# A change to a kernel

A Trainium2 kernel in Tile for eight cores. Each change is traced through the code before it is run; then its result is given, and at the end why.

## The inputs

From the reference program:

~~~python
D_MODEL = 1024
BATCH = 1
SEQ = 512
DEPTH = 2
EPS = 1e-6
N_BRANCH = 3
BRANCH_W = 1024
W_A = BRANCH_W
LRU_BLOCKS = 4
LRU_BLOCK = W_A // LRU_BLOCKS
CONV_W = 4
LRU_C = 8.0
W_B = BRANCH_W
RWKV_HEAD = 64
RWKV_HEADS = W_B // RWKV_HEAD
DECAY_LORA = 64
ICLR_LORA = 64
RWKV_GN_EPS = 64e-5
W_C = BRANCH_W
RET_HEADS = 4
RET_HEAD = W_C // RET_HEADS
RET_CHUNK = 128
ROPE_BASE = 10000.0
RET_GN_EPS = 1e-5
B_COLS = 4 * W_B + DECAY_LORA + ICLR_LORA
C_COLS = 4 * W_C
OFF_GA = W_A
OFF_B = 2 * W_A
OFF_C = OFF_B + B_COLS
OFF_M = OFF_C + C_COLS
N_IN = OFF_M + N_BRANCH * D_MODEL
kernel_name = "hybrid_rglru_rwkv7_retention_gated_merge"
_drawn_inputs = setup_float32
def setup_float32(seed: int = 0) -> dict:
    key = jax.random.key(0)
    ks = jax.random.split(key, 22)
    f32 = jnp.float32
    nrm = lambda k, shp: jax.random.normal(k, shp, f32)
    a_c = jax.random.uniform(ks[8], (DEPTH, W_A), f32, 0.9, 0.999)
    a_base = a_c ** (1.0 / LRU_C)
    return {
        "x": nrm(ks[0], (BATCH, SEQ, D_MODEL)),
        "norm_w": 1.0 + 0.02 * nrm(ks[1], (DEPTH, D_MODEL)),
        "w_in": nrm(ks[2], (DEPTH, D_MODEL, N_IN)) * D_MODEL ** -0.5,
        "b_merge": 0.02 * nrm(ks[3], (DEPTH, N_BRANCH * D_MODEL)),
        "conv_w": nrm(ks[4], (DEPTH, CONV_W, W_A)) * CONV_W ** -0.5,
        "conv_b": 0.02 * nrm(ks[5], (DEPTH, W_A)),
        "lru_gate_w": nrm(ks[6], (DEPTH, 2, LRU_BLOCKS, LRU_BLOCK, LRU_BLOCK)) * LRU_BLOCK ** -0.5,
        "lru_gate_b": 0.02 * nrm(ks[7], (DEPTH, 2, W_A)),
        "lru_lambda": jnp.log(a_base) - jnp.log1p(-a_base),
        "shift_mu": jax.random.uniform(ks[9], (DEPTH, B_COLS), f32),
        "decay_w0": jax.random.uniform(ks[10], (DEPTH, W_B), f32, -6.0, -1.0),
        "decay_w2": nrm(ks[11], (DEPTH, DECAY_LORA, W_B)) * 0.5 * DECAY_LORA ** -0.5,
        "iclr_a0": 0.1 * nrm(ks[12], (DEPTH, W_B)),
        "iclr_a2": nrm(ks[13], (DEPTH, ICLR_LORA, W_B)) * ICLR_LORA ** -0.5,
        "k_k": 0.85 + 0.05 * nrm(ks[14], (DEPTH, W_B)),
        "k_a": 1.0 + 0.05 * nrm(ks[15], (DEPTH, W_B)),
        "r_k": 0.1 * nrm(ks[16], (DEPTH, RWKV_HEADS, RWKV_HEAD)),
        "lnx_w": 1.0 + 0.02 * nrm(ks[17], (DEPTH, W_B)),
        "lnx_b": 0.02 * nrm(ks[18], (DEPTH, W_B)),
        "w_branch": nrm(ks[19], (DEPTH, N_BRANCH, BRANCH_W, D_MODEL)) * BRANCH_W ** -0.5,
        "w_out": nrm(ks[20], (DEPTH, D_MODEL, D_MODEL)) * D_MODEL ** -0.5,
        "final_norm_w": 1.0 + 0.02 * nrm(ks[21], (D_MODEL,)),
    }
def setup_float32(seed=0):
    import zlib
    import numpy as np
    out = dict(_drawn_inputs(seed))
    spreads = {}
    factors = {'b_merge': 8.0,
     'lru_gate_b': 41.992,
     'decay_w2': 6.686,
     'iclr_a0': 4.282,
     'k_k': 3.674,
     'k_a': 2.769,
     'lnx_w': 8.0,
     'lnx_b': 7.979,
     'final_norm_w': 7.553}
    for name, (base, spread) in spreads.items():
        noise = np.random.default_rng([zlib.crc32(name.encode()), seed]).standard_normal(out[name].shape)
        drawn = base * np.exp(spread * noise) if base else spread * noise
        out[name] = __import__('jax').numpy.asarray(drawn.astype(out[name].dtype))
    for name, factor in factors.items():
        out[name] = (out[name] * factor).astype(out[name].dtype)
    return out
def setup_inputs():
    return {k: jnp.asarray(v).astype(jnp.bfloat16) for k, v in setup_float32(0).items()}
~~~

## The kernel

This version passes the check below. Parts that the changes do not touch are left out, as marked.

~~~python
import math
import numpy as np
import ml_dtypes
import concourse.bass as bass
from concourse import mybir
BF = mybir.dt.bfloat16
F32 = mybir.dt.float32
I32 = mybir.dt.int32
A = mybir.ActivationFunctionType
O = mybir.AluOpType
ALL = ("core_a", "core_b", "hbm")
GROUPS = [list(range(8))]
D = 1024
L = 2
DB = {"hh", "S", "U0", "U1", "T0", "T1", "KR", "kh", "bb", "p_v", "p_r", "kp2", "EL", "em2", "PC", "p_k", "An", "tg", "thm0", "thm1", "thm2", "rkp", "sc", "kkn", "Vt", "tmB", "tmH", "W1", "W2", "G", "Nn", "QT", "yb"}
NSEG = 2
T = 512 // NSEG
RT = T // 8
NT = T // 128
NU = 2 * NT
OFF_GA = 1024
OFF_B = 2048
OFF_C = OFF_B + 4224
OFF_M = OFF_C + 4096
DECAY_C = math.exp(-0.5)
WARM = 0.85
MAGIC = 0x5F3759DF
RSQ = (0.37525164, -1.25159851, 1.8763477)
def input_shard_spec():
    last = (None, ALL)
    return {
        "lru_gate_w": (None, None, ("core_a", "core_b"), None, "hbm"),
        "lru_gate_b": (None, None, ALL),
        "lru_lambda": last,
        "decay_w0": last,
        "decay_w2": (None, None, ALL),
        "iclr_a0": last,
        "iclr_a2": (None, None, ALL),
        "k_k": last,
        "k_a": last,
        "r_k": (None, ALL, None),
        "lnx_w": last,
        "lnx_b": last,
        "w_branch": (None, None, None, ALL),
    }
def _consts():
# ... lines 47 to 53 left out
    def add(name, arr):
        nonlocal off
        cols[name] = (off, arr.shape[1])
        parts.append(arr.astype(np.float32))
        off += arr.shape[1]
    add("ident", np.eye(128))
    blk = (j // 64 == i // 64).astype(np.float32)
    add("blk", blk)
# ... lines 62 to 86 left out
class _Plan:
    def __init__(self):
        self.clk = dict(v=0.0, s=0.0, g=0.0, p=0.0, d=0.0)
        self.ready = {}
        self.used = {}
        self.psum = {}
        self.free = {}
        self.freed = {}
        self.defer = False
        self.tab = "e"
    @staticmethod
    def key(ap):
        return ap.tensor.name
    def at(self, *aps):
        return max([0.0] + [self.ready.get(self.key(a), 0.0) for a in aps])
    def put(self, ap, t):
        self.ready[self.key(ap)] = t
    @staticmethod
    def size(ap):
        return int(np.prod(ap.shape)) * (2 if ap.dtype == BF else 4)
    def start(self, op):
        t = max(self.clk[op.eng], self.at(*op.ins))
        k = self.key(op.out)
        return max(t, self.used.get(k, 0.0), self.ready.get(k, 0.0) - 0.1 if op.eng != "p" else 0.0)
# ... lines 111 to 117 left out
        self.clk[op.eng] = t1
# ... lines 119 to 133 left out
        plan = self
# ... lines 135 to 163 left out
def kernel(tc, ins, outs):
# ... lines 165 to 172 left out
    plan = _Plan()
# ... lines 174 to 177 left out
    with es:
        wp = es.enter_context(tc.sbuf_pool(name="wp", bufs=1))
        kp = es.enter_context(tc.sbuf_pool(name="kp", bufs=1))
# ... lines 181 to 183 left out
        PB = {"f": 4, "rw": 4}
        for t_, n_ in PB.items():
            plan.free[t_] = n_
            plan.freed[t_] = [0.0] * n_
        def ptile(tag, shape=None, dt=F32):
            return ps_.tile(shape or [128, 512], dt, name=tag, tag=tag, bufs=PB[tag])
        def gtile(tag, shape, dt, reads):
            while not plan.free[tag]:
                yield None
            plan.free[tag] -= 1
            t = ptile(tag, shape, dt)
            plan.psum[plan.key(t[:])] = (tag, reads)
            plan.used[plan.key(t[:])] = plan.freed[tag].pop(0)
            return t
        def big(shape=None, dt=F32, reads=1):
            return gtile("f", shape, dt, reads)
        def sm(shape=None, dt=F32, reads=1):
            return gtile("rw", shape, dt, reads)
        def rt(shape=None, dt=F32, reads=1):
            return gtile("f", shape, dt, reads)
        def ro(shape=None, dt=F32, reads=1):
            return gtile("f", shape, dt, reads)
        def wk(name, shape=None, dt=BF, bufs=None):
            kw = {"bufs": bufs if bufs is not None else (2 if name in DB or name[:2] in ("sa", "xa") else 1)}
            return sp.tile(shape or [128, T], dt, name=name, tag=name, **kw)
        def dma(o, i, eng=None):
            if eng is None:
                plan.clk["d"] = max(plan.clk["d"], 2.0) + (0.78 if o.shape[-1] >= 256 else 1.46) * int(np.prod(o.shape)) / 131072
                plan.ready[plan.key(o)] = plan.clk["d"] + 2
            return (eng or nc.sync).dma_start(out=o, in_=i)
        xr = kp.tile([RT * NSEG, D], BF, name="xr", tag="xr")
        for sg in range(NSEG):
            dma(xr[sg * RT:(sg + 1) * RT, :], ins["x"][0, bass.ds(pid * RT + sg * T, RT), :])
        cst = kp.tile([128, cst_np.shape[1]], BF, name="cst")
        nc.scalar.dma_start(out=cst[:, 0:514], in_=cst_d[:, 0:514])
        def C(name):
            o, n = ccol[name]
            return cst[:, o:o + n]
        pnw = kp.tile([24, 128], BF, name="pnw")
        dma(pnw[0:16, :], ins["norm_w"][:, :].rearrange("l (k p) -> (l k) p", p=128), nc.scalar)
        dma(pnw[16:24, :], ins["final_norm_w"][:].rearrange("(k p) -> k p", p=128), nc.scalar)
        prm = kp.tile([128, 128], BF, name="prm")
# ... lines 226 to 228 left out
        pspec = []
        def addp(name, src, n=1, lay=True):
            nonlocal row
            if lay:
                for l in range(L):
                    pcol["%s%d" % (name, l)] = row + l * n
            else:
                pcol[name] = row
            tot = n * L if lay else n
            pspec.append((row, tot, src))
            row += tot
# ... lines 240 to 261 left out
        W = []
        rmask = kp.tile([128, 512], BF, name="rmask")
        pend = []
        def hold(o, i_):
            pend.append((o, i_))
        def flush(n=None, dep=None):
            n = len(pend) if n is None else n
            for _ in range(min(n, len(pend))):
                o, i_ = pend.pop(0)
                if dep is not None:
                    plan.clk["d"] = max(plan.clk["d"], plan.clk["p"])
                d_ = dma(o, i_)
                if dep is not None:
                    tc.add_manual_dep(d_.ins, dep.ins.name, mybir.DependencyInfo(mybir.DependencyClass.Sync, mybir.DependencyReason.DATA), reason="pace loads")
        def early(l):
            d = {}
            wv = ins["w_in"][l].rearrange("(k p) n -> p k n", p=128)
            def ld(name, width, src, l=l):
                t = wp.tile([128, 8, width], BF, name="%s%d" % (name, l))
                hold(t[:], src)
                return t
# ... lines 283 to 287 left out
            t = wp.tile([128, 128], BF, name="w2a2%d" % l)
# ... lines 289 to 297 left out
            t = wp.tile([128, 2, 2, 128], BF, name="gw%d" % l)
# ... lines 299 to 303 left out
        def mid(l):
            d = W[l]
            wv = ins["w_in"][l].rearrange("(k p) n -> p k n", p=128)
            def ld2(name, width, src):
                t = wp.tile([128, 8, width], BF, name=name, tag=name)
                hold(t[:], src)
                return t
            d["rq"] = ld2("rq", 256, wv[:, :, bass.ds(OFF_C + half * 256, 256)])
            d["rk"] = ld2("rk", 256, wv[:, :, bass.ds(OFF_C + 1024 + half * 256, 256)])
            t = wp.tile([128, 8, 256], BF, name="rv", tag="rv")
            hold(t[:, :, 0:128], wv[:, :, bass.ds(OFF_C + 2048 + pid * 128, 128)])
            hold(t[:, :, 128:256], wv[:, :, bass.ds(OFF_C + 2048 + mate * 128, 128)])
            d["rv"] = t
            d["ga"] = ld2("ga", 128, wv[:, :, bass.ds(OFF_GA + pid * 128, 128)])
            d["xm"] = ld2("xm", 128, wv[:, :, bass.ds(mate * 128, 128)])
            d["xo"] = ld2("xo", 128, wv[:, :, bass.ds(pid * 128, 128)])
            d["rg"] = ld2("rg", 128, wv[:, :, bass.ds(OFF_C + 3072 + pid * 128, 128)])
        def gates(l):
            d = W[l]
            wv = ins["w_in"][l].rearrange("(k p) n -> p k n", p=128)
            d["pm"] = []
            for n in range(3):
                t = wp.tile([128, 8, 128], BF, name="pm%d" % n, tag="pm%d" % n)
                hold(t[:], wv[:, :, bass.ds(OFF_M + n * 1024 + pid * 128, 128)])
                d["pm"].append(t)
        def late(l):
            d = W[l]
            wv = ins["w_in"][l].rearrange("(k p) n -> p k n", p=128)
            t = wp.tile([128, 24, 128], BF, name="wb", tag="wb")
            for n in (2, 0, 1):
                hold(t[:, n * 8:n * 8 + 8, :], ins["w_branch"][l, n].rearrange("(k p) c -> p k c", p=128))
            d["wb"] = t
            t = wp.tile([128, 8, 1024], BF, name="wo", tag="wo")
            wov = ins["w_out"][l].rearrange("(k p) c -> p k c", p=128)
            for k in range(0, 8, 2):
                hold(t[:, k:k + 2, :], wov[:, k:k + 2, :])
            d["wo"] = t
        early(0)
        mid(0)
        gates(0)
        late(0)
        flush(2)
        for i_, (r0, n, src) in enumerate(pspec):
            dma(prm[r0:r0 + n, :], src, (nc.gpsimd, nc.sync)[i_ % 2])
        flush(3)
        def bc(ap, shape):
            return ap.to_broadcast(shape)
        def rsqrt(x, n, scale, add, mx, name, out_dt=BF, rep=0):
            xx = wk(name + "x", [128, n], F32)
            if mx is not None:
                yield v.tensor_scalar(xx[:], x, scale, mx, O.mult, O.max)
            else:
                yield v.tensor_scalar(xx[:], x, scale, add, O.mult, O.add)
            y = wk(name + "y", [128, n], F32)
            t_ = wk(name + "t", [128, n], F32)
            yield v.tensor_scalar(y[:].bitcast(I32), xx[:].bitcast(I32), -0.5, float(MAGIC), O.mult, O.add)
            yield v.tensor_tensor(t_[:], y[:], y[:], O.mult)
            yield v.tensor_tensor(t_[:], t_[:], xx[:], O.mult)
            yield v.tensor_scalar(xx[:], t_[:], RSQ[0], RSQ[1], O.mult, O.add)
            yield v.tensor_tensor(xx[:], xx[:], t_[:], O.mult)
            o = wk(name + "o", [128, n] if not rep else [128, n, rep], out_dt)
            if rep:
                yield v.scalar_tensor_tensor(o[:], xx[:].unsqueeze(2).to_broadcast([128, n, rep]), RSQ[2], y[:].unsqueeze(2).to_broadcast([128, n, rep]), O.add, O.mult)
            else:
                yield v.scalar_tensor_tensor(o[:], xx[:], RSQ[2], y[:], O.add, O.mult)
            return o
        def allgather(dst, src, pat):
            cc, recv = opened[0], opened[1].pop(0)
            inc = cc.remote_dma_broadcast_einops(dst, src, remote_sem=recv, **pat)
            cc.wait_inc(recv, inc, acquire=[dst])
            d0 = max(plan.clk["d"], plan.at(src) + 0.5)
            plan.clk["d"] = d0 + 1.456 * plan.size(src) * (1 if "rearrange" in pat else 8) / 524288
            plan.put(dst, plan.clk["d"] + (1.0 if "rearrange" in pat else 0.6))
        opened = [None, []]
        def opencc(outs_):
            @contextmanager
            def f():
                with tc.collective(replica_groups=GROUPS, shared_outs=outs_, sems=len(outs_)) as cc:
                    opened[0], opened[1] = cc, list(cc.sems)
                    yield
            return f()
        def norm_rows(sg):
            xs = xT[:, :, sg * RT:(sg + 1) * RT]
            sq = wk("rsq", [128, 8, RT])
            yield v.tensor_tensor(sq[:], xs, xs, O.mult)
            pp = yield from ro([128, RT])
            for k in range(8):
                yield pe.matmul(pp[:], lhsT=C("ones"), rhs=sq[:, k, :], start=(k == 0), stop=(k == 7))
            rs = yield from rsqrt(pp[:], RT, 1.0 / D, 1e-6, None, "rn", F32)
            tmp = wk("rtmp", [128, 8, RT], F32)
            yield v.tensor_tensor(tmp[:], xs, bc(rs[:].unsqueeze(1), [128, 8, RT]), O.mult)
            return tmp
        last = [None]
        def new_h():
            return gp.tile([128, 8, 8, RT], BF, name="hT", tag="hT", bufs=3)
        lastw = [None]
        def new_wl():
            return gp.tile([128, 8, RT], F32, name="wlT", tag="wlT", bufs=3)
        def ensure(wt):
            while any(plan.key(o_) == plan.key(wt[:]) for o_, _ in pend):
                flush(1, pmm[0])
        def send_h(l, sg, hT, wlT):
            tmp = yield from norm_rows(sg)
            hm = gp.tile([128, 8, RT], BF, name="hm", tag="hm")
            c0 = 8 * l
            yield v.tensor_tensor(hm[:], tmp[:], bc(PN[:, c0:c0 + 8].unsqueeze(2), [128, 8, RT]), O.mult)
            allgather(hT[:], hm[:], dict(repeat="R p k t -> S p k R t"))
            ensure(W[l]["wl"])
# ... lines 412 to 420 left out
        def stage(l, sg):
# ... lines 422 to 427 left out
            def turn(name):
                while fq is not None and name not in fq:
                    yield None
            def after(*names):
                while fp is not None and not set(names) <= fp:
                    yield None
            def sends():
                while owner[0] != (l, sg):
                    yield None
# ... lines 437 to 442 left out
            def proj(wt, lo=0, al=None, reads=1):
                ensure(wt)
                p = yield from (al or big)([128, T], reads=reads)
                for k in range(8):
                    mm = yield pe.matmul(p[:], lhsT=wt[:, k, lo:lo + 128], rhs=hT[:, k, :, :].rearrange("p r t -> p (r t)"), start=(k == 0), stop=(k == 7))
                return p
            def shift(name, p, mu, omu):
                a = wk("sa", [128, T + 1], F32, bufs=3)
                hal = kp.tile([128, 1], F32, name="hal_%s%d" % (name, l)) if first else cy["hal" + name]
# ... lines 452 to 454 left out
                else:
                    yield v.tensor_copy(a[:, 0:1], hal[:])
                yield s.activation(a[:, 1:T + 1], p[:], A.Copy, scale=mu)
                o = wk("p_" + name)
                yield v.scalar_tensor_tensor(o[:], p[:], omu, a[:, 0:T], O.mult, O.add)
                if sg < NSEG - 1:
                    yield v.tensor_copy(hal[:], a[:, T:T + 1])
                return o
            def psh(nm, key, j):
                return (yield from shift(nm, (yield from proj(w[key], 0, sm if nm != "g" else None, 2)), pc("mu", l, j), px("omu", l, j)))
            def spread(rn_, heads, al=sm):
                pb = yield from al([128, T])
                for tt in range(NT):
                    if heads == 2:
                        lh = rn_[:, tt * 2:tt * 2 + 2, :].rearrange("p h c -> p (h c)")
                    else:
                        lh = bc(rn_[:, tt:tt + 1], [128, 128])
                    yield pe.matmul(pb[:, tt * 128:(tt + 1) * 128], lhsT=lh, rhs=C("ident"), start=True, stop=True)
                return pb
            def got(nm):
                while nm not in bx:
                    yield None
                return bx[nm]
            def th_p():
                yield from turn("p")
                bx["kx"] = yield from psh("k", "k", 1)
                bx["rx"] = yield from psh("r", "r", 0)
                bx["vx"] = yield from psh("v", "v", 2)
                fl.add("p")
            def th_d():
                yield from turn("front")
                wla = yield from shift("wl", WL[l, sg][:].rearrange("p r t -> p (r t)"), pc("muL", l), px("omuL", l))
                tw = wk("tw", [64, T])
                yield s.activation(tw[:], wla[0:64, :], A.Tanh)
                ensure(w["w2a2"])
                z = yield from sm([128, T])
                yield pe.matmul(z[:], lhsT=w["w2a2"][0:64, :], rhs=tw[:], start=True, stop=True)
                za = yield from sm([128, T])
                yield pe.matmul(za[:], lhsT=w["w2a2"][64:128, :], rhs=wla[64:128, :], start=True, stop=True)
                thd = wk("thd", None, F32)
                yield s.activation(thd[:], z[:], A.Tanh, scale=0.5, bias=px("hw0", l))
                thA = wk("thA")
                yield s.activation(thA[:], za[:], A.Tanh, scale=0.5, bias=px("ha0", l))
                ldc = wk("ldc", None, F32)
                yield v.tensor_scalar(ldc[:], thd[:], -0.5 * DECAY_C, -0.5 * DECAY_C, O.mult, O.add)
                Lc = wk("Lc", None, F32)
                yield v.tensor_tensor_scan(Lc[:], C("rst"), ldc[:], 0.0, O.mult, O.add)
                EL = wk("EL", [128, NT, 130], BF)
# ... lines 503 to 505 left out
                em2 = wk("em2")
                yield s.activation(em2[:], Lc[:], A.Exp, scale=-1.0, bias=cbias[:, 0:1])
                PC = wk("PC", [128, NT], F32)
                yield s.activation(PC[:], Lc3[:, :, 127], A.Exp)
                bx["dec"] = EL, em2, PC, thA
            def th_x():
# ... lines 512 to 517 left out
                for tt in range(NT):
                    ts_ = slice(tt * 128, tt * 128 + 128)
                    yield pe.transpose(ptr[:, 0, tt, :], bb[:, ts_], C("ident"))
                    yield pe.transpose(ptr[:, 1, tt, :], kh[:, ts_], C("ident"))
                    yield pe.transpose(ptr[:, 2, tt, :], KR[:, tt, 0, :], C("ident"))
                yield s.copy(tmB[:], ptr[:, 0])
                yield s.copy(tmH[:], ptr[:, 1])
# ... lines 525 to 528 left out
                for tt in range(NT):
                    yield pe.matmul(pv[:, tt, :], lhsT=vx[:, tt * 128:tt * 128 + 128], rhs=C("center"), start=True, stop=True)
                Vt = wk("Vt", [128, NT, 128])
                yield s.copy(Vt[:], pv[:])
                sc = yield from got("sc")
                px1 = yield from sm([128, 2, NT, 64])
                for h in range(2):
                    for tt in range(NT):
                        yield pe.matmul(px1[:, h, tt, :], lhsT=sc[:, h * NT + tt, 2, :], rhs=Vt[:, tt, 64 * h:64 * h + 64], start=True, stop=True)
                yield v.tensor_copy(Rr[:, :, :, 64:128], px1[:])
                bx["tm"] = tmB, tmH, Vt, Rr
            def th_b():
# ... lines 541 to 546 left out
                pbn = yield from sm([128, T])
                yield pe.matmul(pbn[:], lhsT=RKM[l][:], rhs=rkp[:], start=True, stop=True)
                bon = wk("bon")
                yield v.tensor_tensor(bon[:], pbn[:], vx[:], O.mult)
                tg = yield from got("tg")
                yield v.scalar_tensor_tensor(bon[:], bon[:], px("hlb", l), tg[:], O.add, O.mult)
                bx["btg"] = bon
            def th_r():
                yield from turn("front")
                kx = yield from got("kx")
                ksq = wk("ksq")
                yield s.activation(ksq[:], kx[:], A.Square, scale=pc("kk", l))
                pss = yield from sm([128, NU])
                for tt in range(NT):
                    yield pe.matmul(pss[:, tt * 2:tt * 2 + 2], lhsT=ksq[:, tt * 128:(tt + 1) * 128], rhs=C("sel"), start=True, stop=True)
                rn = yield from rsqrt(pss[:], NU, 1.0, None, 1e-24, "kn", rep=64)
                nb = yield from spread(rn, 2)
                kkn = wk("kkn")
                yield v.scalar_tensor_tensor(kkn[:], kx[:], pc("kk", l), nb[:], O.mult, O.mult)
                KR = wk("KR", [128, NT, 2, 128])
                r3 = lambda ap: ap.rearrange("p (n t) -> p n t", n=NT)
                EL, em2, PC, thA = yield from got("dec")
                yield v.tensor_tensor(KR[:, :, 0, :], r3(kkn[:]), EL[:, :, 1:129], O.mult)
                kka = wk("kka")
                yield v.scalar_tensor_tensor(kka[:], thA[:], 1.0, kkn[:], O.add, O.mult)
                bb = wk("bb")
                yield v.tensor_tensor(bb[:], kka[:], em2[:], O.mult)
                rx = yield from got("rx")
                yield v.tensor_tensor(KR[:, :, 1, :], r3(rx[:]), EL[:, :, 2:130], O.mult)
                kf = wk("kf")
                yield v.tensor_scalar(kf[:], thA[:], pc("ka", l), px("ka2", l), O.mult, O.add)
                kp2 = wk("kp2")
                yield v.tensor_tensor(kp2[:], kx[:], kf[:], O.mult)
# ... lines 580 to 583 left out
                fl.add("front")
                sc = wk("sc", [128, NU, 4, 128])
                An = wk("An", [128, NU, 128])
                for h in range(2):
                    hs = slice(64 * h, 64 * h + 64)
                    for tt in range(NT):
                        u = h * NT + tt
                        ts_ = slice(tt * 128, tt * 128 + 128)
                        pq = yield from sm([128, 4, 128])
                        yield pe.matmul(pq[:, 0:2, :], lhsT=bb[hs, ts_], rhs=KR[hs, tt, :, :], start=True, stop=True)
                        yield pe.matmul(pq[:, 2:4, :], lhsT=kh[hs, ts_], rhs=KR[hs, tt, :, :], start=True, stop=True)
                        yield v.tensor_tensor(sc[:, u], pq[:], C("smask").rearrange("p (a b) -> p a b", a=4), O.mult)
                    pa = yield from sm([128, NT, 128])
                    for tt in range(NT):
                        ts_ = slice(tt * 128, tt * 128 + 128)
                        yield pe.matmul(pa[:, tt, :], lhsT=KR[hs, tt, 0, :], rhs=bb[hs, ts_], start=True, stop=True)
                    yield v.tensor_tensor(An[:, h * NT:(h + 1) * NT, :], pa[:], bc(C("amask").unsqueeze(1), [128, NT, 128]), O.mult)
                bx["sc"] = sc
                shp = [128, NU, 128]
                U = wk("U0", shp)
                Tm = wk("T0", shp)
                idb = bc(C("ident").unsqueeze(1), shp)
                yield v.tensor_tensor(U[:], sc[:, :, 0, :], bc(C("lv0").unsqueeze(1), shp), O.mult)
                yield v.tensor_tensor(U[:], U[:], idb, O.add)
# ... lines 608 to 612 left out
                    def odd(ap):
                        return ap.rearrange("p (b two c) -> p b two c", two=2, c=sz)[:, :, 1, :]
                    def even(ap):
                        return ap.rearrange("p (b two c) -> p b two c", two=2, c=sz)[:, :, 0, :]
                    def cols(tile_, par_):
                        return tile_[:].rearrange("p u (b two c) -> p (u b) two c", two=2, c=sz)[:, :, par_, :]
# ... lines 619 to 651 left out
                for tt in range(NT):
                    for h in range(2):
                        o = pg[64 * h:64 * h + 64, tt, :]
                        idh = C("ident")[:, 64 * h:64 * h + 64]
                        yield pe.matmul(o, lhsT=idh, rhs=idh, start=True, stop=False)
                        yield pe.matmul(o, lhsT=W2[:, tt, h, :], rhs=tmB[:, tt, 64 * h:64 * h + 64], start=False, stop=True)
                G = wk("G", [128, NT, 64])
                yield s.copy(G[:], pg[:])
                pqt = yield from sm([128, T])
                for tt in range(NT):
                    for h in range(2):
                        yield pe.matmul(pqt[64 * h:64 * h + 64, tt * 128:tt * 128 + 128], lhsT=W2[:, tt, h, :], rhs=sc[:, h * NT + tt, 1, :], start=True, stop=True)
                QT = wk("QT")
                yield v.tensor_tensor(r3(QT[:]), r3(pqt[:]), KR[:, :, 1, :], O.add)
                yb = wk("yb")
                for tt in range(NT):
# ... lines 668 to 670 left out
                    S = cy.get("S")
                    for h in range(2):
                        o = py[64 * h:64 * h + 64, :]
                        yield pe.matmul(o, lhsT=W1[:, tt, h, :], rhs=sc[:, h * NT + tt, 1, :], start=True, stop=False)
                        yield pe.matmul(o, lhsT=Vt[:, tt, 64 * h:64 * h + 64], rhs=sc[:, h * NT + tt, 3, :], start=False, stop=(S is None))
                        if S is not None:
                            yield pe.matmul(o, lhsT=S[64 * h:64 * h + 64, :], rhs=QT[64 * h:64 * h + 64, tt * 128:tt * 128 + 128], start=False, stop=True)
                    yield s.copy(yb[:, tt * 128:tt * 128 + 128], py[:])
                    if not (sg == NSEG - 1 and tt == NT - 1):
                        Sn = wk("S", [128, 64], BF, bufs=3)
                        pst = yield from sm([128, 64])
                        for h in range(2):
                            hs = slice(64 * h, 64 * h + 64)
                            yield pe.matmul(pst[hs, :], lhsT=tmB[:, tt, hs], rhs=W1[:, tt, h, :], start=True, stop=False)
                            yield pe.matmul(pst[hs, :], lhsT=tmH[:, tt, hs], rhs=Vt[:, tt, hs], start=False, stop=(S is None))
                            if S is not None:
                                yield pe.matmul(pst[hs, :], lhsT=G[hs, tt, :], rhs=S[hs, :], start=False, stop=True)
                        yield s.mul(Sn[:], pst[:], PC[:, tt:tt + 1])
                        cy["S"] = Sn
                fl.add("S")
                yield from turn("R")
                ysq = wk("ysq")
                yield s.activation(ysq[:], yb[:], A.Square)
                tg = yield from got("tg")
                yw = wk("yw")
                yield v.scalar_tensor_tensor(yw[:], yb[:], px("hlw", l), tg[:], O.mult, O.mult)
                pvs = yield from sm([128, NU])
                for tt in range(NT):
                    yield pe.matmul(pvs[:, tt * 2:tt * 2 + 2], lhsT=ysq[:, tt * 128:(tt + 1) * 128], rhs=C("sel"), start=True, stop=True)
                rv = yield from rsqrt(pvs[:], NU, 1.0 / 64, 64e-5, None, "yv", rep=64)
                yield v.tensor_tensor(yw[:], yw[:], (yield from spread(rv, 2))[:], O.mult)
                btg = yield from got("btg")
                ysb = gp.tile([128, T], BF, name="ysb", tag="ysb")
                yield v.tensor_tensor(ysb[:], yw[:], btg[:], O.add)
                fl.add("R")
                yield from sends()
                allgather(YT["B"][:], ysb[:], dict(repeat="R p t -> S p R t"))
                fl.add("YB")
            def th_g():
                yield from turn("g")
                yield from after("g")
                gx = yield from psh("g", "g", 3)
                tg = wk("tg")
                yield s.activation(tg[:], gx[:], A.Tanh, scale=0.5)
                yield v.scalar_tensor_tensor(tg[:], tg[:], 1.0, gx[:], O.add, O.mult)
                bx["tg"] = tg
                fl.add("g")
            def th_c():
                yield from turn("C")
                def rot(key, name, dst):
                    xb = wk("xrot", [128, 2, T])
                    for e in range(2):
                        yield s.copy(xb[:, e, :], (yield from proj(w[key], 128 * e))[:])
                    mc = wk("mcr", [128, 2, T])
                    ms = wk("msr", [128, 2, T])
                    cs = C("cos")[:, t0:t0 + T].unsqueeze(1).to_broadcast([128, 2, T])
                    sn = C("sin")[:, t0:t0 + T].unsqueeze(1).to_broadcast([128, 2, T])
                    yield v.tensor_tensor(mc[:], xb[:], cs, O.mult)
                    yield v.tensor_tensor(ms[:], xb[:], sn, O.mult)
                    yield v.tensor_tensor(dst[:, 0, :], mc[:, 0, :], ms[:, 1, :], O.subtract)
                    yield v.tensor_tensor(dst[:, 1, :], mc[:, 1, :], ms[:, 0, :], O.add)
# ... lines 732 to 736 left out
                for tt in range(NT):
                    ensure(w["rv"])
                    pv = yield from big([128, 256])
                    for k in range(8):
                        nr = 128 // RT
                        yield pe.matmul(pv[:], lhsT=hT[:, k, tt * nr:(tt + 1) * nr, :].rearrange("p r t -> p (r t)"), rhs=w["rv"][:, k, :], start=(k == 0), stop=(k == 7))
                    mean = wk("rmean", [128, 1], F32)
                    vf = wk("rvf", [128, 256])
# ... lines 745 to 754 left out
                for jt in range(njt):
                    i0 = max(t0, jt * 128)
                    n = t0 + T - i0
                    kt_, lj = cy["kT%d" % (jt // NT)], jt % NT
# ... lines 759 to 763 left out
                    sts.append((st, i0, n))
                ob = wk("ob")
                osq = wk("osq", [128, 2, T])
                for e in range(2):
                    po = yield from rt([128, T], reads=2 if e == 0 else 1)
                    for jt in range(njt):
                        st, i0, n = sts[jt]
                        yield pe.matmul(po[:, i0 - t0:T], lhsT=cy["rvt%d" % (jt // NT)][:, jt % NT, 128 * e:128 * e + 128], rhs=st[:, 0:n], start=(jt == 0), stop=(jt == njt - 1))
                    if e == 0:
                        yield s.copy(ob[:], po[:])
                    yield s.activation(osq[:, e], po[:], A.Square)
                pvs = yield from rt([128, NT])
                for tt in range(NT):
                    for e in range(2):
                        yield pe.matmul(pvs[:, tt:tt + 1], lhsT=osq[:, e, tt * 128:(tt + 1) * 128], rhs=C("ones")[:, 0:1], start=(e == 0), stop=(e == 1))
                rv = yield from rsqrt(pvs[:], NT, 1.0 / 256, 1e-5, None, "ov")
                yield v.tensor_tensor(ob[:], ob[:], (yield from spread(rv, 1, rt))[:], O.mult)
                pg_ = yield from proj(w["rg"], reads=2)
                tg = wk("tgc")
                yield s.activation(tg[:], pg_[:], A.Tanh, scale=0.5)
                yield v.scalar_tensor_tensor(tg[:], tg[:], 1.0, pg_[:], O.add, O.mult)
                ysc = gp.tile([128, T], BF, name="ysc", tag="ysc")
                yield v.scalar_tensor_tensor(ysc[:], ob[:], 0.5, tg[:], O.mult, O.mult)
                fl.add("C")
                yield from sends()
                allgather(YT["C"][:], ysc[:], dict(repeat="R p t -> S p R t"))
                fl.add("YC")
            def th_a():
                yield from turn("A")
                while "rg" not in w:
                    yield None
                cv = []
                for key, cw, cb in (("xo", "cwo", "cbo"), ("xm", "cwm", "cbm")):
                    yield from after("cv" + key)
                    xa = wk("xa" + key, [128, T + 4])
# ... lines 799 to 808 left out
                    o = wk("conv" + key)
                    yield s.activation(o[:], pcv[:], A.Identity, bias=pc(cb, l))
                    cv.append(o)
                th = []
                for gi in range(2):
                    ensure(w["gw"])
                    p = yield from rt([128, T])
                    for e in range(2):
                        yield pe.matmul(p[:], lhsT=w["gw"][:, e, gi, :], rhs=cv[e][:], start=(e == 0), stop=(e == 1))
                    t_ = wk("th%d" % gi, None, F32)
                    yield s.activation(t_[:], p[:], A.Tanh, scale=0.5, bias=px("hgb", l, gi))
                    th.append(t_)
                av = wk("av", None, F32)
                yield s.activation(av[:], th[0][:], A.Exp, scale=px("c2", l), bias=px("c2", l))
                tu = wk("tu", None, F32)
                yield s.activation(tu[:], th[0][:], A.Tanh, scale=px("nc2", l), bias=px("nc2", l))
                m2 = wk("m2", None, F32)
                yield s.activation(m2[:], av[:], A.Square)
# ... lines 827 to 842 left out
                ysa = gp.tile([128, T], BF, name="ysa", tag="ysa")
# ... lines 844 to 861 left out
            def th_t():
# ... lines 863 to 867 left out
                for n in (2, 0, 1):
                    Y = YT["ABC"[n]]
# ... lines 870 to 879 left out
                ms_ = gp.tile([128, T], BF, name="mgs", tag="mgs")
                yield v.tensor_tensor(ms_[:], mg[0][:], mg[2][:], O.add)
                MT = YT["MT"]
# ... lines 883 to 895 left out
                else:
                    FO = YT["next"]
# ... lines 898 to 900 left out
        def finish(sg, FO):
            tmp = yield from norm_rows(sg)
            c0 = 16
            fm = wk("fm", [128, 8, RT])
            yield v.tensor_tensor(fm[:], tmp[:], bc(PN[:, c0:c0 + 8].unsqueeze(2), [128, 8, RT]), O.mult)
            po = yield from ro([RT, 8, 128], BF)
            for k in range(8):
                yield pe.transpose(po[:, k, :], fm[:, k, :], C("ident"))
            fo = kp.tile([RT, D], BF, name="xr_fo", tag="xr")
            yield s.copy(fo[:], po[:].rearrange("p k c -> p (k c)"))
            allgather(FO[:], fo[:], dict(repeat="R p f -> S R p f"))
        hs_ = [new_h() for sg in range(NSEG)]
        E_ = mybir.EngineType
        es.enter_context(tc.manual_schedule(engines={E_.PE, E_.DVE, E_.Activation, E_.Pool}))
        NR = RT * NSEG
        xT = kp.tile([128, 8, NR], F32, name="xT")
        sq0 = wk("xrot", [128, 8, NR], BF)
        for hb in range(2):
            pt = ptile("f", [128, 4, NR], BF)
            for k in range(4):
                pe.transpose(pt[:, k, :], xr[:, (hb * 4 + k) * 128:(hb * 4 + k + 1) * 128], C("ident")[0:NR, 0:NR])
            hs = slice(hb * 4, hb * 4 + 4)
            s.activation(sq0[:, hs, :], pt[:], A.Square)
            v.tensor_copy(xT[:, hs, :], pt[:])
        pp0 = ptile("f", [128, NR])
        for k in range(8):
            pe.matmul(pp0[:], lhsT=C("ones"), rhs=sq0[:, k, :], start=(k == 0), stop=(k == 7))
        pt = ptile("f", [128, 24], BF)
        pe.transpose(pt[:], pnw[:], C("ident")[0:24, 0:24])
        PN = kp.tile([128, 24], F32, name="PN")
        v.tensor_copy(PN[:], pt[:])
        def now(gen_):
            r_ = None
            while True:
                try:
                    r_ = gen_.send(r_)
                except StopIteration as e_:
                    return e_.value
        rs0 = now(rsqrt(pp0[:], NR, 1.0 / D, 1e-6, None, "rz", F32))
        wls_ = [new_wl() for sg in range(NSEG)]
        hms = []
        with opencc([h_[:] for h_ in hs_] + [w_[:] for w_ in wls_]):
            for sg in range(NSEG):
                cs_ = slice(sg * RT, (sg + 1) * RT)
                tmp = wk("rtmp", [128, 8, RT], F32)
                v.tensor_tensor(tmp[:], xT[:, :, cs_], bc(rs0[:, cs_].unsqueeze(1), [128, 8, RT]), O.mult)
                hm = gp.tile([128, 8, RT], BF, name="hm", tag="hm")
                hmi = v.tensor_tensor(hm[:], tmp[:], bc(PN[:, 0:8].unsqueeze(2), [128, 8, RT]), O.mult)
                allgather(hs_[sg][:], hm[:], dict(repeat="R p k t -> S p k R t"))
                hms.append((hm, hmi))
                H[0, sg] = hs_[sg]
            pt = ptile("f", [128, 128], BF)
            pe.transpose(pt[:], prm[:], C("ident"))
            P = kp.tile([128, 128], F32, name="P")
            v.tensor_copy(P[:], pt[:])
            for sg in range(NSEG):
                hm = hms[sg][0]
# ... lines 958 to 963 left out
                WL[0, sg] = wls_[sg]
        plan.clk.update(v=11.0, s=11.0, g=11.0, p=11.0, d=11.6)
        for sg in range(NSEG):
            plan.put(hs_[sg][:], 12.4 + 1.5 * sg)
            plan.put(wls_[sg][:], 13.4 + 0.4 * sg)
        flush(None, wli)
        PX = kp.tile([128, L, 24], F32, name="PX")
        def pc(name, l, j=0):
            c = pcol["%s%d" % (name, l)] + j
            return P[:, c:c + 1]
        xcol = {"omu": 0, "omuL": 4, "hw0": 5, "ha0": 6, "ka2": 7, "hlw": 8, "hlb": 9, "c2": 10, "nc2": 11, "hgb": 12, "hbm": 14, "t0": 17, "t1": 18}
        def px(name, l, j=0, n=1):
            c = xcol[name] + j
            return PX[:, l, c:c + n]
# ... lines 978 to 981 left out
        slam = PX[:, :, xcol["t1"]]
        v.tensor_scalar(slam, lam, -1.0, 0.0, O.mult, O.max)
        v.scalar_tensor_tensor(tlam, slam, -2.0, lam, O.mult, O.subtract)
        s.activation(tlam, tlam, A.Exp)
        s.activation(tlam, tlam, A.Ln, bias=1.0)
        v.tensor_tensor(tlam, tlam, slam, O.add)
        RKM = []
        DG = {}
        for l in range(L):
            c0 = pcol["mu%d" % l]
            v.tensor_scalar(px("omu", l, 0, 4), P[:, c0:c0 + 4], -1.0, 1.0, O.mult, O.add)
            v.tensor_scalar(px("omuL", l), pc("muL", l), -1.0, 1.0, O.mult, O.add)
            v.tensor_scalar(px("hw0", l), pc("w0", l), 0.5, None, O.mult)
            v.tensor_scalar(px("ha0", l), pc("a0", l), 0.5, None, O.mult)
            v.tensor_scalar(px("ka2", l), pc("ka", l), -1.0, 2.0, O.mult, O.add)
            v.tensor_scalar(px("hlw", l), pc("lw", l), 0.5, None, O.mult)
            v.tensor_scalar(px("hlb", l), pc("lb", l), 0.5, None, O.mult)
            cb = pcol["gb%d" % l]
            v.tensor_scalar(px("hgb", l, 0, 2), P[:, cb:cb + 2], 0.5, None, O.mult)
            cb = pcol["bm%d" % l]
            v.tensor_scalar(px("hbm", l, 0, 3), P[:, cb:cb + 3], 0.5, None, O.mult)
            v.tensor_scalar(px("c2", l), px("t0", l), -4.0, None, O.mult)
            v.tensor_scalar(px("nc2", l), px("t0", l), 4.0, None, O.mult)
            t = kp.tile([128, 128], BF, name="rkm%d" % l)
            v.tensor_scalar(t[:], C("blk"), pc("rk", l), 0.25, O.mult, O.mult)
            RKM.append(t)
            for cw in ("cwo", "cwm"):
                DG[l, cw] = kp.tile([128, 4, 128], BF, name="dg%s%d" % (cw, l))
                for jx in range(4):
                    g.tensor_scalar(DG[l, cw][:, jx, :], C("ident"), pc(cw, l, jx), None, O.mult)
        Xz = {}
        for m in range(1, 7):
            Xz[m] = kp.tile([128, NU, 128], BF, name="xz%d" % m)
            g.memset(Xz[m][:], 0.0)
        cbias = kp.tile([128, 2], F32, name="cbias")
        v.memset(cbias[:, 0:1], -math.log(2.0))
        import concourse.tile as _t
        print("FREE", _t.free_sbuf_bytes_per_partition(tc))
        def warm(op):
            if op.eng != "p" or op.name != "matmul" or not op.k.get("start") or op.out.dtype != F32:
                return
            m_, n_ = op.out.shape[0], int(np.prod(op.out.shape[1:]))
            if n_ < 32:
                return
            fill = cst[:, 0:n_]
            if len(op.out.shape) == 3:
                fill = fill.rearrange("p (b c) -> p b c", c=op.out.shape[2])
            k_ = plan.key(op.out)
            t0 = max(plan.clk["p"], plan.used.get(k_, 0.0))
            n = int(WARM * (plan.start(op) - t0) / max(0.032, 0.00083 * n_))
            for _ in range(n):
                nc.tensor.matmul(op.out, lhsT=C("ident")[:, 0:m_], rhs=fill, start=True, stop=True)
        order = [(l, sg) for l in range(L) for sg in range(NSEG)]
        prio = {k_: i for i, k_ in enumerate("trdpxbgcam")}
# ... lines 1036 to 1039 left out
        plan.defer = True
        if True:
            while True:
# ... lines 1043 to 1051 left out
                if owner[0] is None and nstage < len(order) and order[nstage] in started:
                    l, sg = order[nstage]
                    YT.clear()
                    for n_ in "CAB":
                        YT[n_] = gp.tile([128, 8, T], BF, name="Y" + n_, tag="Y" + n_, bufs=1)
                    YT["MT"] = gp.tile([128, 8, RT], BF, name="MT", tag="MT")
                    YT["next"] = new_h() if l + 1 < L else nc.dram_tensor("FO%d" % sg, [8, RT, D], BF)
# ... lines 1059 to 1099 left out
~~~

## The check

Each version is built for the chip and then run in the instruction-level simulator with its race detector on. The run must end, and the outputs must be finite and agree with the reference within bounds. A version can fail by a data race, a semaphore race, a deadlock, NaN or inf, wrong values, a read of memory that it has not written, or a refusal by the build. The simulator fills memory that was never written with NaN and refuses most reads of bytes that still belong to an earlier tile. Tile gives a tile its slot at its first write; tiles of one tag take their slots in the order in which the code first writes them, while other ready work may be reordered; a deadlock over slots is found when the kernel is built.

## Change 1, to the kernel above

~~~diff
--- before.py
+++ after.py
@@ -24,8 +24,6 @@
 OFF_M = OFF_C + 4096
 DECAY_C = math.exp(-0.5)
 WARM = 0.85
-MAGIC = 0x5F3759DF
-RSQ = (0.37525164, -1.25159851, 1.8763477)
 def input_shard_spec():
     last = (None, ALL)
     return {
@@ -348,29 +346,17 @@
         flush(3)
         def bc(ap, shape):
             return ap.to_broadcast(shape)
-        def rsqrt(x, n, scale, add, mx, name, out_dt=BF, rep=0):
+        def rsqrt(x, n, op, c, name, out_dt=BF):
+            o = wk(name + "o", [128, n], out_dt)
             xx = wk(name + "x", [128, n], F32)
-            if mx is not None:
-                yield v.tensor_scalar(xx[:], x, scale, mx, O.mult, O.max)
-            else:
-                yield v.tensor_scalar(xx[:], x, scale, add, O.mult, O.add)
-            y = wk(name + "y", [128, n], F32)
-            t_ = wk(name + "t", [128, n], F32)
-            yield v.tensor_scalar(y[:].bitcast(I32), xx[:].bitcast(I32), -0.5, float(MAGIC), O.mult, O.add)
-            yield v.tensor_tensor(t_[:], y[:], y[:], O.mult)
-            yield v.tensor_tensor(t_[:], t_[:], xx[:], O.mult)
-            yield v.tensor_scalar(xx[:], t_[:], RSQ[0], RSQ[1], O.mult, O.add)
-            yield v.tensor_tensor(xx[:], xx[:], t_[:], O.mult)
-            o = wk(name + "o", [128, n] if not rep else [128, n, rep], out_dt)
-            if rep:
-                yield v.scalar_tensor_tensor(o[:], xx[:].unsqueeze(2).to_broadcast([128, n, rep]), RSQ[2], y[:].unsqueeze(2).to_broadcast([128, n, rep]), O.add, O.mult)
-            else:
-                yield v.scalar_tensor_tensor(o[:], xx[:], RSQ[2], y[:], O.add, O.mult)
+            yield v.tensor_scalar(xx[:], x, c, None, op)
+            yield g.tensor_tensor(o[:], xx[:], mhalf[:, 0:n], O.pow)
             return o
         def allgather(dst, src, pat):
             cc, recv = opened[0], opened[1].pop(0)
             inc = cc.remote_dma_broadcast_einops(dst, src, remote_sem=recv, **pat)
             cc.wait_inc(recv, inc, acquire=[dst])
+            plan.clk["g"] = max(plan.clk["g"], plan.at(src))
             d0 = max(plan.clk["d"], plan.at(src) + 0.5)
             plan.clk["d"] = d0 + 1.456 * plan.size(src) * (1 if "rearrange" in pat else 8) / 524288
             plan.put(dst, plan.clk["d"] + (1.0 if "rearrange" in pat else 0.6))
@@ -389,10 +375,12 @@
             pp = yield from ro([128, RT])
             for k in range(8):
                 yield pe.matmul(pp[:], lhsT=C("ones"), rhs=sq[:, k, :], start=(k == 0), stop=(k == 7))
-            rs = yield from rsqrt(pp[:], RT, 1.0 / D, 1e-6, None, "rn", F32)
+            rs = yield from rsqrt(pp[:], RT, O.add, D * 1e-6, "rn", F32)
             tmp = wk("rtmp", [128, 8, RT], F32)
             yield v.tensor_tensor(tmp[:], xs, bc(rs[:].unsqueeze(1), [128, 8, RT]), O.mult)
             return tmp
+        mhalf = kp.tile([128, 64], F32, name="mhalf")
+        v.memset(mhalf[:], -0.5)
         last = [None]
         def new_h():
             return gp.tile([128, 8, 8, RT], BF, name="hT", tag="hT", bufs=3)
@@ -466,7 +454,7 @@
                 pb = yield from al([128, T])
                 for tt in range(NT):
                     if heads == 2:
-                        lh = rn_[:, tt * 2:tt * 2 + 2, :].rearrange("p h c -> p (h c)")
+                        lh = rn_[:, tt * 2:tt * 2 + 2].unsqueeze(2).to_broadcast([128, 2, 64])
                     else:
                         lh = bc(rn_[:, tt:tt + 1], [128, 128])
                     yield pe.matmul(pb[:, tt * 128:(tt + 1) * 128], lhsT=lh, rhs=C("ident"), start=True, stop=True)
@@ -559,7 +547,7 @@
                 pss = yield from sm([128, NU])
                 for tt in range(NT):
                     yield pe.matmul(pss[:, tt * 2:tt * 2 + 2], lhsT=ksq[:, tt * 128:(tt + 1) * 128], rhs=C("sel"), start=True, stop=True)
-                rn = yield from rsqrt(pss[:], NU, 1.0, None, 1e-24, "kn", rep=64)
+                rn = yield from rsqrt(pss[:], NU, O.max, 1e-24, "kn")
                 nb = yield from spread(rn, 2)
                 kkn = wk("kkn")
                 yield v.scalar_tensor_tensor(kkn[:], kx[:], pc("kk", l), nb[:], O.mult, O.mult)
@@ -697,7 +685,7 @@
                 pvs = yield from sm([128, NU])
                 for tt in range(NT):
                     yield pe.matmul(pvs[:, tt * 2:tt * 2 + 2], lhsT=ysq[:, tt * 128:(tt + 1) * 128], rhs=C("sel"), start=True, stop=True)
-                rv = yield from rsqrt(pvs[:], NU, 1.0 / 64, 64e-5, None, "yv", rep=64)
+                rv = yield from rsqrt(pvs[:], NU, O.add, 64 * 64e-5, "yv")
                 yield v.tensor_tensor(yw[:], yw[:], (yield from spread(rv, 2))[:], O.mult)
                 btg = yield from got("btg")
                 ysb = gp.tile([128, T], BF, name="ysb", tag="ysb")
@@ -776,14 +764,14 @@
                 for tt in range(NT):
                     for e in range(2):
                         yield pe.matmul(pvs[:, tt:tt + 1], lhsT=osq[:, e, tt * 128:(tt + 1) * 128], rhs=C("ones")[:, 0:1], start=(e == 0), stop=(e == 1))
-                rv = yield from rsqrt(pvs[:], NT, 1.0 / 256, 1e-5, None, "ov")
+                rv = yield from rsqrt(pvs[:], NT, O.add, 256e-5, "ov")
                 yield v.tensor_tensor(ob[:], ob[:], (yield from spread(rv, 1, rt))[:], O.mult)
                 pg_ = yield from proj(w["rg"], reads=2)
                 tg = wk("tgc")
                 yield s.activation(tg[:], pg_[:], A.Tanh, scale=0.5)
                 yield v.scalar_tensor_tensor(tg[:], tg[:], 1.0, pg_[:], O.add, O.mult)
                 ysc = gp.tile([128, T], BF, name="ysc", tag="ysc")
-                yield v.scalar_tensor_tensor(ysc[:], ob[:], 0.5, tg[:], O.mult, O.mult)
+                yield v.scalar_tensor_tensor(ysc[:], ob[:], 8.0, tg[:], O.mult, O.mult)
                 fl.add("C")
                 yield from sends()
                 allgather(YT["C"][:], ysc[:], dict(repeat="R p t -> S p R t"))
@@ -928,7 +916,7 @@
         pt = ptile("f", [128, 24], BF)
         pe.transpose(pt[:], pnw[:], C("ident")[0:24, 0:24])
         PN = kp.tile([128, 24], F32, name="PN")
-        v.tensor_copy(PN[:], pt[:])
+        s.mul(PN[:], pt[:], math.sqrt(D))
         def now(gen_):
             r_ = None
             while True:
@@ -936,7 +924,7 @@
                     r_ = gen_.send(r_)
                 except StopIteration as e_:
                     return e_.value
-        rs0 = now(rsqrt(pp0[:], NR, 1.0 / D, 1e-6, None, "rz", F32))
+        rs0 = now(rsqrt(pp0[:], NR, O.add, D * 1e-6, "rz", F32))
         wls_ = [new_wl() for sg in range(NSEG)]
         hms = []
         with opencc([h_[:] for h_ in hs_] + [w_[:] for w_ in wls_]):
@@ -994,7 +982,7 @@
             v.tensor_scalar(px("hw0", l), pc("w0", l), 0.5, None, O.mult)
             v.tensor_scalar(px("ha0", l), pc("a0", l), 0.5, None, O.mult)
             v.tensor_scalar(px("ka2", l), pc("ka", l), -1.0, 2.0, O.mult, O.add)
-            v.tensor_scalar(px("hlw", l), pc("lw", l), 0.5, None, O.mult)
+            v.tensor_scalar(px("hlw", l), pc("lw", l), 4.0, None, O.mult)
             v.tensor_scalar(px("hlb", l), pc("lb", l), 0.5, None, O.mult)
             cb = pcol["gb%d" % l]
             v.tensor_scalar(px("hgb", l, 0, 2), P[:, cb:cb + 2], 0.5, None, O.mult)
~~~

### Trace

**Step 1. Hunks in order.**
- `MAGIC` and `RSQ` are removed.
- `rsqrt` takes `(x, n, op, c, name, out_dt)`. It keeps tags `name+"o"` and `name+"x"` and drops `"y"`, `"t"` and `rep`. The sequence becomes one `v.tensor_scalar` and one `g.tensor_tensor(..., O.pow)`.
- `allgather` gains `plan.clk["g"] = max(...)`.
- `norm_rows` passes `O.add, D * 1e-6`.
- `mhalf` [128, 64] F32 is added in `kp`, with `v.memset(mhalf[:], -0.5)`.
- `spread` builds its two-head `lhsT` by a broadcast [128, 2, 64].
- The calls `kn`, `yv`, `ov` and `rz` take the new arguments.
- `ysc` uses 8.0 in place of 0.5.
- `PN` is written by `s.mul(..., math.sqrt(D))`.
- `hlw` uses 4.0 in place of 0.5.

**Step 2. Removed names.** Among the printed lines, `MAGIC` and `RSQ` occur only at their definitions and in the old `rsqrt`. Every printed call has the new signature: `rn`, `kn`, `yv`, `ov`, `rz`. Parts of th_a, th_c and th_t are left out and are not guessed at.

**Step 3. Algebra of the row norm.** Old: (s/1024 + 1e-6)^-0.5. New: (s + 1024e-6)^-0.5, which is the old value divided by 32. Does every consumer get the 32 back? `norm_rows` feeds `send_h` and `finish`, and both multiply by `PN[:, c0:c0 + 8]`. The opening block's `hm` multiplies by `PN[:, 0:8]`. `PN` now holds 32 times the weights in all 24 columns, both layers and the final norm. The factors cancel, for `rs0` as well.

**Step 4. Algebra of the heads.**
- `yv`: old (s/64 + 64e-5)^-0.5 equals 8·(s + 64·64e-5)^-0.5. `hlw` goes from 0.5 to 4.0, a factor of 8, and the printed use of `hlw` is in `yw`, which `rv` multiplies. The bonus path uses `hlb`, unchanged at 0.5.
- `ov`: old (s/256 + 1e-5)^-0.5 equals 16·(s + 256e-5)^-0.5, and 0.5·16 = 8.0 in `ysc`.
- `kn`: scale was 1.0 and max 1e-24, and the new form is the same. Its upper bound is 1e12, finite in bf16.

The bases of the power are sums of squares plus a positive constant, or are clamped by the max. None is zero or negative, so no NaN comes from the power.

**Step 5. The operand `mhalf[:, 0:n]`.** The widths are n = RT = 256/8 = 32, NR = 64, NU = 4 and NT = 2. The largest is 64, equal to the tile's width, so no slice runs out of bounds. Who writes it before the first read? The memset is traced right after `norm_rows` is defined, before `rs0 = now(...)`, whose pow is the first reader. It covers all 128 by 64 elements. Tile records that DVE write and makes the Pool read wait for it, so no unwritten read follows.

**Step 6. Engine legality of the pow.** The Trainium skill's PSUM page says GpSimd cannot touch PSUM. Does the pow do so? `x` is PSUM (`pp`, `pss`, `pvs`, `pp0`), but only `v.tensor_scalar(xx[:], x, c, None, op)` reads it. The Pool operands `xx` and `mhalf` and the output `o` come from SBUF pools. The form with `None` and one op is used elsewhere, as in `v.tensor_scalar(px("hw0", l), pc("w0", l), 0.5, None, O.mult)`. The skill does not list pow for Pool, so acceptance of `O.pow` remains a residual uncertainty.

**Step 7. Cross-core ordering inside Pool.** The skill's GPSIMD page warns that a Pool instruction reading partitions another core wrote in the previous Pool instruction needs a wait. The pow is elementwise on the same partitions, and its inputs are written by DVE. Its outputs are read by DVE or PE, which Tile orders with semaphores. No printed Pool instruction reads an `o`.

**Step 8. Slots.** `o` is now requested before `xx`, but a slot is given at first write, so `xx` still takes its slot first and `o` at the pow. With one buffer per tag, could a second `norm_rows` lock? A second `xx` write waits for the first pow, which waits for the first `xx` and for readers of the preceding `o`. Those are the DVE multiply into `tmp`, traced earlier in that generator. The old form put eight DVE operations in one such chain; the new one has fewer places to interleave.

Could Pool block itself at `allgather`? Its source is produced by an operation yielded before the call, and anything that source needs from Pool was yielded earlier still. The driver's lines are left out. On the printed order no Pool operation waits for a later one. The new `clk["g"]` line changes a planning estimate.

**Step 9. PSUM accounting.** `sm` and `ro` tiles for these sums have `reads=1`. The old code read `x` once, and the new code reads it once. The banks are returned after the same count.

**Step 10. The broadcast `lhsT`.** For tt = 0 the columns are rn[0] 64 times and rn[1] 64 times; for tt = 1, rn[2] and rn[3]. The old materialised tile gave the same 128 columns in the same order. Is a stepless operand legal? The one-head branch `bc(rn_[:, tt:tt + 1], [128, 128])` already feeds a zero step to the stationary side. Here there are two free dimensions, 2×64 = 128 weights, with the partition in dim 0 as the SBUF page requires. The page describes operands as up to 4-D, so the pattern fits. Whether the builder wants a flat stationary operand is not shown. Both operands are bf16, since `o` defaults to BF.

**Step 11. `PN` on ScalarE.** `s.mul` reads PSUM bf16 and writes SBUF F32, with an immediate of 32. ScalarE may read any dtype from PSUM. The readers of `PN` follow in trace order. `mhalf` adds 256 bytes per partition, while both `rep` tiles and all `y` and `t` tiles go, so space does not grow.

**Step 12. Weighing.** No fault was found on the printed lines. The riskiest access is the Pool pow. Its operands are SBUF, closed by `v.tensor_scalar(xx[:], x, c, None, op)` taking the PSUM read, and by the full memset of `mhalf`. What remains is a refusal by the build of `O.pow` on Pool or of the 3-D `lhsT`, possible but unsupported. The forecast is that the version passes.

Verdict before the run: it passes the check (chance of passing: 80 in 100).

### Result

The version was refused by the build.

~~~text
AssertionError: matmul: the stationary operand (lhsT) lowers to [[4, 128], [1, 2], [0, 64]], which must be a [K, M] pattern with exactly one free dimension (got 3 dims including the partition dim); slice or rearrange lhsT so its free dims merge (the compiler back end: "RHS AP can only have one free dimension")
~~~

## Trying a fix

The message refuses a stationary operand `[[4, 128], [1, 2], [0, 64]]`. The 4 is the row of the `NU` = 4 wide tile from `rsqrt`, over 128 partitions; step 1 count 2 is the two heads, and step 0 count 64 is the broadcast. Merging needs the outer step to equal 64·0, and it is 1. The changed two-head line in `spread` sets this off, for both `kn` and `yv`; step 10 left it open. The old tile held every repeat in memory, so its pattern merged. A repair has to give each matmul one free dimension: one head per matmul, step 0 count 64, into the 64 output partitions of that head. Restoring a repeated tile would serve too, but would take back the compact root. No other printed `lhsT` has this slip.

~~~diff
--- before.py
+++ after.py
@@ -454,9 +454,8 @@
                 pb = yield from al([128, T])
                 for tt in range(NT):
-                    if heads == 2:
-                        lh = rn_[:, tt * 2:tt * 2 + 2].unsqueeze(2).to_broadcast([128, 2, 64])
-                    else:
-                        lh = bc(rn_[:, tt:tt + 1], [128, 128])
-                    yield pe.matmul(pb[:, tt * 128:(tt + 1) * 128], lhsT=lh, rhs=C("ident"), start=True, stop=True)
+                    m = 128 // heads
+                    for h in range(heads):
+                        c = tt * heads + h
+                        yield pe.matmul(pb[m * h:m * h + m, tt * 128:(tt + 1) * 128], lhsT=bc(rn_[:, c:c + 1], [128, m]), rhs=C("ident"), start=True, stop=True)
                 return pb
             def got(nm):
~~~

Each stationary operand is now one column repeated 64 or 128 times, the form the one-head branch already used. Column `tt * 2 + h` matches how `pss` and `pvs` are filled, and the outputs at partitions 0 and 64 follow `pqt`. Four matmuls replace two; none accumulates, they cover the whole tile, and the tile count is unchanged. The refusal may have hidden another of `O.pow` on Pool, or a changed order in the planner. Passing is more likely than not. Chance of passing: 82 in 100.

The patched version passed the check.

The run confirms that every stationary operand is now accepted, and that the build takes `O.pow` on Pool, with outputs within bounds; the patched version was not run on a chip. The patch cures the fault for the check and keeps the whole change, at the price of two more matmuls in each two-head `spread`. The repeated tile named as an alternative was not tried. The printed code shows no other place to mend.

## Why change 1 failed

The rule comes from the matmul builder: outside `perf_mode=DoubleRow`, a stationary operand is a [K, M] pattern, and all its free dims have to merge into one. Before the change, `rep=64` wrote the repeats into memory, and `.rearrange("p h c -> p (h c)")` flattened them, so the 128 columns lay contiguous at step 1 and formed a single free dim.

On a chip. The build refuses this version, so no program exists and nothing reaches a chip.

The trace in hindsight. Step 10 went wrong. It found the operand, counted "two free dimensions, 2×64 = 128 weights", and concluded "The page describes operands as up to 4-D, so the pattern fits". That is the general tensor layout, not the matmul builder's requirement on `lhsT`. The one-head branch it took as precedent, `bc(rn_[:, tt:tt + 1], [128, 128])`, has one free dim, so it shows that step 0 is accepted and nothing about two dims. Step 10 noted that a flat operand might be wanted, and step 12 listed the 3-D `lhsT` as "possible but unsupported", yet neither worked out the merge.

The eight Vector operations of step 8 come out only if the multiply into `tmp` is counted; the old `rsqrt` itself issued seven. The doubt over `O.pow` on Pool in steps 6 and 12 did not come true, since the patched version keeps it and passes.

To carry over. When a change replaces a materialised, flattened `lhsT` with a broadcast view, write out its [step, count] pairs and check that the free dims merge into one. A one-dim broadcast elsewhere is no precedent for a view with two.
